# A change to a kernel

A Trainium2 kernel in Tile. Each change is traced through the code before it is run; then its result is given, and at the end why.

## The inputs

From the reference program:

~~~python
D_MODEL = 1024
BATCH = 1
SEQ = 512
DEPTH = 1
CHUNK = 64
EPS = 1e-6
A_HEADS = 8
A_DK = 128
A_DV = 256
CONV_W = 4
B_HEADS = 4
B_DK = 256
B_DV = 512
ROPE_BASE = 10000.0
D_FF = 4 * D_MODEL
A_QK = A_HEADS * A_DK
A_V = A_HEADS * A_DV
B_QK = B_HEADS * B_DK
B_V = B_HEADS * B_DV
IN_SIZES = (A_QK, A_QK, A_V, A_V, A_HEADS, A_HEADS, B_QK, B_QK, B_V, B_V, D_MODEL, D_MODEL)
D_IN = sum(IN_SIZES)
kernel_name = "hybrid_gdn_retention_sandwich_block"
_drawn_inputs = setup_inputs
def setup_inputs(seed: int = 0) -> dict:
    key = jax.random.key(seed)
    ks = jax.random.split(key, 16)
    L = DEPTH
    def nrm(k, shape, fan_in):
        return jax.random.normal(k, shape, jnp.float32) * fan_in ** -0.5
    def gain(k, shape):
        return 1.0 + 0.05 * jax.random.normal(k, shape, jnp.float32)
    x = jax.random.normal(ks[0], (BATCH, SEQ, D_MODEL), jnp.float32)
    dt = jnp.exp(jax.random.uniform(ks[8], (L, A_HEADS), jnp.float32,
                                    minval=math.log(1e-3), maxval=math.log(1e-1)))
    dt_bias = dt + jnp.log(-jnp.expm1(-dt))
    a_log = jnp.log(jax.random.uniform(ks[9], (L, A_HEADS), jnp.float32, minval=1.0, maxval=16.0))
    return {
        "x": x,
        "norm_mix_pre": gain(ks[1], (L, D_MODEL)),
        "norm_mix_post": gain(ks[2], (L, D_MODEL)),
        "norm_mlp_pre": gain(ks[3], (L, D_MODEL)),
        "norm_mlp_post": gain(ks[4], (L, D_MODEL)),
        "w_in": nrm(ks[5], (L, D_MODEL, D_IN), D_MODEL),
        "conv_a": nrm(ks[6], (L, CONV_W, 2 * A_QK + A_V), CONV_W),
        "a_log": a_log,
        "dt_bias": dt_bias,
        "norm_a": gain(ks[7], (L, A_DV)),
        "norm_b": gain(ks[10], (L, B_V)),
        "w_br_a": nrm(ks[11], (L, A_V, D_MODEL), A_V),
        "w_br_b": nrm(ks[12], (L, B_V, D_MODEL), B_V),
        "w_out": nrm(ks[13], (L, D_MODEL, D_MODEL), D_MODEL),
        "w_up": nrm(ks[14], (L, D_MODEL, D_FF), D_MODEL),
        "w_down": nrm(ks[15], (L, D_FF, D_MODEL), D_FF),
    }
def setup_inputs(seed=0):
    import zlib
    import numpy as np
    out = dict(_drawn_inputs(seed))
    spreads = {}
    factors = {}
    for name, (base, spread) in spreads.items():
        noise = np.random.default_rng([zlib.crc32(name.encode()), seed]).standard_normal(out[name].shape)
        drawn = base * np.exp(spread * noise) if base else spread * noise
        out[name] = __import__('jax').numpy.asarray(drawn.astype(out[name].dtype))
    for name, factor in factors.items():
        out[name] = (out[name] * factor).astype(out[name].dtype)
    return out
~~~

## The kernel

This version passes the check below. Parts that the changes do not touch are left out, as marked.

~~~python
import itertools
from contextlib import ExitStack
import numpy as np
import concourse.bass as bass
import concourse.tile as tile
from concourse import mybir
from concourse._compat import with_exitstack
F32 = mybir.dt.float32
F32R = mybir.dt.float32r
I32 = mybir.dt.int32
BF16 = mybir.dt.bfloat16
AF = mybir.ActivationFunctionType
ALU = mybir.AluOpType
PSUM = bass.MemoryType.PSUM
DRAM = bass.MemoryType.DRAM
P = 128
T = 512
D = 1024
EPS = 1e-6
OFF_QA, OFF_KA, OFF_VA, OFF_ZA = 0, 1024, 2048, 4096
OFF_BA = 6144
OFF_QB, OFF_KB, OFF_VB, OFF_GB = 6160, 7184, 8208, 10256
OFF_GA, OFF_GBR = 12304, 13328
DFF = 4096
# ... lines 25 to 49 left out
def hybrid_block_kernel(ctx: ExitStack, tc: tile.TileContext, a: dict, out: bass.AP):
# ... lines 51 to 55 left out
    cp = ctx.enter_context(tc.tile_pool(name="cp", bufs=1))
    ring = ctx.enter_context(tc.tile_pool(name="ring", bufs=3))
# ... lines 58 to 63 left out
    act = ctx.enter_context(tc.tile_pool(name="act", bufs=2))
    sm = ctx.enter_context(tc.tile_pool(name="sm", bufs=2))
    seen, passed = (sm.tile([1, 80], F32, tag=f"mark{i}", name="mark", bufs=1) for i in range(2))
    psm = ctx.enter_context(tc.tile_pool(name="psm", bufs=4, space=PSUM))
    psx = ctx.enter_context(tc.tile_pool(name="psx", bufs=4, space=PSUM))
    dr = ctx.enter_context(tc.tile_pool(name="dr", bufs=2, space=DRAM))
    def mm3(ps, lhs, rhs, first, last):
        lh, ll = lhs
        rh, rl = rhs
        nc.tensor.matmul(ps, lh, rh, start=first, stop=False)
        nc.tensor.matmul(ps, lh, rl, start=False, stop=False)
        return nc.tensor.matmul(ps, ll, rh, start=False, stop=last)
    def weights(src, k0, nk, c0, ncols, keep=None, paced=True):
        n = nk * ncols
        i = next(loads)
        pool, tag = raw_pools[i % len(raw_pools)]
        raw = pool.tile([P, 1024], F32, tag=tag, name="raw", bufs=2)
        load = nc.sync.dma_start(
            raw[:, :n].rearrange("p (k c) -> p k c", k=nk),
            src[k0 * P : (k0 + nk) * P, c0 : c0 + ncols].rearrange("(k p) c -> p k c", p=P),
        )
        copies, adds = trickle.pop(0) if paced and i >= 13 and trickle else ([], [])
        with tc.issue_after(load.ins):
            for copy in copies:
                copy()
        wts = split_weights(raw, n, nk, keep, 200 if i >= 6 else 0, held.get(i))
        for pair in adds:
            accumulate_behind(wts[0][0:1, 0, 0:1], pair)
        return wts
    def accumulate_behind(element, pair):
        k = next(marks)
        nc.scalar.copy(seen[:, k : k + 1], element)
        mark = nc.gpsimd.tensor_copy(passed[:, k : k + 1], seen[:, k : k + 1])
        with tc.issue_after(mark.ins):
            accumulate(*pair)
    def accumulate(dst, src):
        tc.keep_in_program_order(nc.gpsimd.dma_start(dst, src, accum_op=ALU.add))
    def split_weights(raw, n, nk, keep=None, ahead=200, behind=None):
        if keep is None:
            hi = ring.tile([P, 1024], F32R, tag="whi", name="whi")
            lo = ring.tile([P, 1024], F32R, tag="wlo", name="wlo")
# ... lines 105 to 117 left out
    class BlockSums:
        def __init__(self, src, c1, c2, tag, krow0=0):
            def block(kh, c):
                rows = slice((krow0 + 4 * kh) * P, (krow0 + 4 * kh + 4) * P)
                return src[rows, c : c + 512].rearrange("(k p) c -> p k c", p=P)
            self.w12, self.first = block(0, c2), [block(0, c1), block(0, c1), block(1, c2), block(1, c1)]
            self.t = [dr.tile([P, 4, 512], F32, tag=f"{tag}{i}", name="sums", bufs=1) for i in range(4)]
        def copies(self):
            def copy(i, k):
                nc.sync.dma_start(self.t[i][:, k : k + 2, :], self.first[i][:, k : k + 2, :])
            return [lambda i=i, k=k: copy(i, k) for i in (2, 1, 3, 0) for k in (0, 2)]
        def adds(self):
            for i, k in itertools.product((2, 0, 1, 3), (0, 2)):
                src = (self.w12, self.t[2], self.w12, self.t[1])[i]
                yield self.t[i][:, k : k + 2, :], src[:, k : k + 2, :]
        def weights(self, i, ks, keep=None):
            return block_weights(self.t[i - 1][:, 2 * ks : 2 * ks + 2, :], keep)
    def block_weights(block, keep=None):
        n = next(loads)
        pool, tag = raw_pools[n % len(raw_pools)]
        raw = pool.tile([P, 1024], F32, tag=tag, name="raw", bufs=2)
        nc.sync.dma_start(raw.rearrange("p (k c) -> p k c", k=2), block)
        return split_weights(raw, 1024, 2, keep)
    def seven(src, c1, c2, sums, product, temp, out, krow0=0):
        def bank(pool):
            if pool is psx:
                return [psx.tile([P, T], F32, tag="dl", name="dl", bufs=3) for _ in range(2)]
            return [psm.tile([P, T], F32, tag="mm", name="mm") for _ in range(2)]
        def plain(pss, x, kh, c, first):
            for ks in range(2):
                product(pss, x, ks, weights(src, krow0 + 4 * kh + 2 * ks, 2, c, 512, paced=False), first)
        def summed(pss, x, i, first):
            for ks in range(2):
                product(pss, x, ks, sums.weights(i, ks), first)
# ... lines 152 to 176 left out
    def seven_rows(src, c1, c2, sums, product, temp, acc, done, keeps, krow0):
        def bank(pool, tag, bufs):
            return [pool.tile([P, T], F32, tag=tag, name=tag, bufs=bufs) for _ in range(2)]
        def plain(pss, x, kh, c, first):
            for ks in range(2):
                product(pss, x, ks, weights(src, krow0 + 4 * kh + 2 * ks, 2, c, 512, paced=False), first)
        def summed(pss, x, i, first):
            for ks in range(2):
                product(pss, x, ks, sums.weights(i, ks), first)
        def row_by_row(pss, x, i, first, then):
            wts = [sums.weights(i, ks, next(keeps)) for ks in range(2)]
            for t in range(2):
                for ks in range(2):
                    product(pss, x, ks, wts[ks], first, [t])
                then(t)
        def add(th, ch, u, op, rows=range(2)):
            for t in rows:
                dst = acc(2 * th + t, ch)
                nc.vector.tensor_tensor(dst, dst, u[t], op)
# ... lines 196 to 207 left out
        summed(c, "s1", 1, True)
        with tc.high_priority(400):
            add(1, 1, c, ALU.add)
        add(0, 1, u2, ALU.subtract)
        plain(a, "12", 1, c1, False)
        add(0, 0, a, ALU.add)
        plain(c, "s4", 1, c2, False)
        for t in range(2):
            add(0, 1, c, ALU.add, [t])
            done(t, (0, 1))
        add(1, 1, u2, ALU.subtract)
        add(1, 0, u2, ALU.add)
        d = bank(psx, "dl", 3)
        def right(t):
            with tc.high_priority(400):
                add(1, 1, d, ALU.subtract, [t])
        def left(t):
            with tc.high_priority(100):
                add(1, 0, d, ALU.add, [t])
            done(2 + t, (1, 0))
        row_by_row(d, "s3", 3, True, right)
        row_by_row(d, "22", 4, False, left)
    def row_product(quarters):
        pinned = [False]
        def product(pss, x, ks, wts, first, rows=range(2)):
            wh, wl = wts
            xh, xl = quarters[x]
            for t in rows:
                tt = slice(t * P, (t + 1) * P)
                for kk in range(2):
                    k = 2 * ks + kk
                    lhs, rhs = (xh[:, k, tt], xl[:, k, tt]), (wh[:, kk, :], wl[:, kk, :])
                    for i in range(3):
                        m = nc.tensor.matmul(
                            pss[t], lhs[i // 2], rhs[i % 2],
                            start=first and k + i == 0, stop=k + i == 5, skip_group_check=not first,
                        )
                        if pinned[0]:
                            tc.keep_in_program_order(m)
                        pinned[0] = True
        return product
    steps = []
    def feature_major(src, xs, c0, ncols, kts, krow0=0, paced=True):
        nf = ncols // P
        pss = [psm.tile([P, xs[0].shape[2]], F32, tag="mm", name="mm") for _ in range(nf)]
# ... lines 253 to 268 left out
    def token_major(src, lhs, c0, kts, krow0=0):
        pss = [psm.tile([P, T], F32, tag="mm", name="mm") for _ in range(4)]
# ... lines 271 to 284 left out
    def x_tile(kt):
        return [x[:, kt, :] for x in xs]
    def rsqrt(xv, n, name):
        yi = sm.tile([P, n], I32, tag=f"rs_i{n}", name="rs_i")
        y = sm.tile([P, n], F32, tag=f"rs_{name}", name="rs_y")
        t = sm.tile([P, n], F32, tag=f"rs_t{n}", name="rs_t")
        nc.vector.tensor_scalar(yi, xv.bitcast(I32), 1, None, ALU.logical_shift_right)
        nc.vector.tensor_scalar(y.bitcast(I32), yi, -1, 1597463007, ALU.mult, ALU.add)
        for _ in range(3):
            nc.vector.scalar_tensor_tensor(t, y, -0.5, y, ALU.mult, ALU.mult)
            nc.vector.tensor_tensor(t, t, xv, ALU.mult)
            nc.vector.scalar_tensor_tensor(y, t, 1.5, y, ALU.add, ALU.mult)
        return y
    def split_from(ps, hi, lo, scale):
        done = nc.scalar.activation(hi, ps, AF.Copy, scale=scale)
        nc.vector.scalar_tensor_tensor(lo, ps, scale, hi, ALU.mult, ALU.subtract)
        return done
    cmat = cp.tile([P, 3 * P], F32, name="cmat")
    ident, tri = cmat[:, 0:P], cmat[:, P : 2 * P]
    ab = cp.tile([P, 16], F32, name="ab")
    ones = cp.tile([P, P], F32, name="ones")
    nc.vector.memset(ones, 1.0)
    later = cp.tile([P, P], F32R, name="later")
    vecs = cp.tile([P, 18], F32, name="vecs")
    convw = cp.tile([P, P], F32, name="convw")
    na, nb = vecs[:, 0:2], vecs[:, 2:18]
    def transpose(ps, src):
        nc.tensor.transpose(ps, src, ident)
    xs = [act.tile([P, 8, T], F32R, tag="actT", name="actT") for _ in range(2)]
    acc = cp.tile([P, 8, T], F32, name="acc")
    eg = cp.tile([P, 4, 8], F32, name="eg")
    neg_eg = cp.tile([P, 4, 8], F32, name="neg_eg")
    egl = cp.tile([P, 4, 8], F32, name="egl")
    beta = cp.tile([P, 4, 8], F32, name="beta")
    ghi = cp.tile([P, 4, 8], F32, name="ghi")
    glo = cp.tile([P, 4, 8], F32, name="glo")
    def root(v):
        n = v.shape[1]
        y = sm.tile([P, n], F32, tag=f"nr_y{n}", name="nr_y")
        nc.scalar.activation(y, v, AF.Sqrt)
        nc.vector.reciprocal(y, y)
        t = sm.tile([P, n], F32, tag=f"nr_t{n}", name="nr_t")
        nc.vector.scalar_tensor_tensor(t, y, -0.5, y, ALU.mult, ALU.mult)
        nc.vector.tensor_tensor(t, t, v, ALU.mult)
        nc.vector.scalar_tensor_tensor(y, t, 1.5, y, ALU.add, ALU.mult)
        return y
    def inverse_root(s, eps=None, more=None):
        y, r, v = (sm.tile([P, 1], F32, tag=f"ir_{nm}", name="ir") for nm in "yrv")
        if more is None:
            nc.scalar.activation(y, s, AF.Sqrt, bias=eps)
            nc.vector.tensor_scalar(v, s, -0.5, -0.5 * EPS, ALU.mult, ALU.add)
        else:
            nc.vector.tensor_scalar(v, s, -0.5, -0.5 * EPS, ALU.mult, ALU.add)
            nc.scalar.activation(y, v, AF.Sqrt, bias=more, scale=-2.0)
            w = sm.tile([P, 1], F32, tag="ir_w", name="ir")
            nc.vector.scalar_tensor_tensor(w, more, -0.5, v, ALU.mult, ALU.add)
            v = w
        nc.vector.reciprocal(y, y)
        nc.vector.scalar_tensor_tensor(r, y, v, y, ALU.mult, ALU.mult)
        nc.vector.scalar_tensor_tensor(y, r, 1.5, y, ALU.add, ALU.mult)
        return y
    def rows_to_features(xn, t, dst):
        tt = slice(t * P, (t + 1) * P)
        for half in range(2):
            ps = psx.tile([P, 4, P], F32, tag="dl", name="tr", bufs=3)
            for kk in range(4):
                k = half * 4 + kk
                transpose(ps[:, kk, :], xn[:, k * P : (k + 1) * P])
            ks = slice(half * 4, half * 4 + 4)
            nc.scalar.copy(dst[0][:, ks, tt], ps)
            nc.vector.tensor_tensor(dst[1][:, ks, tt], ps, dst[0][:, ks, tt], ALU.subtract)
    with tc.tile_pool(name="xp", bufs=2) as xp:
        one = xp.tile([1, P], F32, name="one", bufs=1)
        nc.vector.memset(one, 1.0)
        warm = xp.tile([P, T], BF16, name="warm", bufs=1)
        nc.vector.memset(warm, 0.0)
        eps = xp.tile([P, 1], F32, name="eps", bufs=1)
        nc.vector.memset(eps, EPS)
        first = xp.tile([1, 1], F32, name="first", bufs=1)
        nc.scalar.activation(first, one[:, 0:1], AF.Sqrt)
        nc.scalar.dma_start(ident, a["c_mat"][:, 0:P])
        wm_in = xp.tile([8, P], F32, name="wm_in", bufs=1)
        nc.scalar.dma_start(wm_in, a["norm_mix_pre"][0].rearrange("(k c) -> k c", c=P))
        pw = psx.tile([P, T], F32, tag="dl", name="dl", bufs=3)
        for _ in range(16):
            nc.tensor.matmul(pw, warm[:, 0:P], warm, start=True, stop=True)
        xts = [xp.tile([P, D], F32, tag="x", name="x", bufs=4) for _ in range(4)]
        wba = xp.tile([P, 8, 16], F32, name="wba", bufs=1)
        def normed(pair):
            for i in range(2):
                x = xts[2 * pair + i]
                junk = xp.tile([P, D], BF16, tag="junk", name="junk")
                s = xp.tile([P, 1], F32, tag="xv", name="xv")
                nc.scalar.activation(junk, x, AF.Square, scale=D**-0.5, accum_out=s)
                y = inverse_root(s, eps)
                for half in range(2):
                    xh = x[:, half * 512 : half * 512 + 512]
                    if half and i:
                        done = nc.scalar.activation(xh, xh, AF.Copy, scale=y)
                    else:
                        nc.vector.tensor_scalar(xh, xh, y, None, ALU.mult)
            return done
        def key_weights(k2):
            return weights(w_in, 2 * k2, 2, OFF_KA, 512)
        def load_rows(pair):
            for t in (2 * pair, 2 * pair + 1):
                nc.sync.dma_start(xts[t], x_d[t * P : (t + 1) * P, :])
        load_rows(0)
        with tc.issue_after(normed(0).ins):
            kept = [key_weights(0)]
        vecs_in = xp.tile([P, P], F32, name="vecs_in")
        nc.vector.memset(vecs_in, 0.0)
        nc.gpsimd.dma_start(vecs_in[0:2, :], a["norm_a"][0].rearrange("(k c) -> k c", c=P))
        nc.gpsimd.dma_start(vecs_in[2:18, :], a["norm_b"][0].rearrange("(k c) -> k c", c=P))
        conv_in = xp.tile([P, P], F32, name="conv_in")
        nc.gpsimd.dma_start(conv_in, a["conv_a"][0].rearrange("t (k c) -> (t k) c", c=P))
        nc.gpsimd.dma_start(ab[:, 0:8], a["a_log"][0].partition_broadcast(P))
        nc.gpsimd.dma_start(ab[:, 8:16], a["dt_bias"][0].partition_broadcast(P))
        wcol = xp.tile([P, 8], F32, name="wcol", bufs=1)
        pv = psx.tile([P, 4, P], F32, tag="dl", name="tr", bufs=3)
        nc.tensor.transpose(pv[:, 0, 0:8], wm_in, ident[0:8, 0:8])
        nc.vector.tensor_copy(wcol, pv[:, 0, 0:8])
        pba = psx.tile([P, 4, P], F32, tag="tr", name="pba", bufs=1).rearrange("p c n -> p (c n)")[0:32, :]
        pk0 = [psm.tile([P, T], F32, tag="mm", name="mm") for _ in range(4)]
        def token_features(pair):
            tt = slice(2 * pair * P, (2 * pair + 2) * P)
            done = []
            for k2 in range(4):
                ps = psx.tile([P, 2, 256], F32, tag="dl", name="tr", bufs=3)
                for kk in range(2):
                    k = 2 * k2 + kk
                    for i in range(2):
                        transpose(ps[:, kk, i * P : (i + 1) * P], xts[2 * pair + i][:, k * P : (k + 1) * P])
                for kk in range(2):
                    k = 2 * k2 + kk
                    done.append(split_from(ps[:, kk, :], xs[0][:, k, tt], xs[1][:, k, tt], wcol[:, k : k + 1]))
            return done
        def beta_decay(pair):
            tt = slice(256 * pair, 256 * pair + 256)
            for kt in range(8):
                for i in range(2):
                    nc.tensor.matmul(
                        pba[:, tt], wba2[:, kt, :], xs[i][:, kt, tt],
                        start=pair + kt + i == 0, stop=kt + i == 8, skip_group_check=pair == 1,
                    )
        def first_keys(k2, wts, pairs):
            for f, pair, kk in itertools.product(range(4), pairs, range(2)):
                tt = slice(256 * pair, 256 * pair + 256)
                fs = slice(f * P, (f + 1) * P)
                kt = 2 * k2 + kk
                for i in range(3):
                    nc.tensor.matmul(
                        pk0[f][:, tt], wts[i // 2][:, kk, fs], xs[i % 2][:, kt, tt],
                        start=pair + kt + i == 0, stop=kt + i == 9, skip_group_check=pair == 1,
                    )
        turned = token_features(0)
        with tc.issue_after(turned[3].ins):
            kept.append(key_weights(1))
        load_rows(1)
        nc.sync.dma_start(wba, w_in[:, OFF_BA : OFF_BA + 16].rearrange("(k p) c -> p k c", p=P))
        nc.sync.dma_start(cmat[:, P : 3 * P], a["c_mat"][:, P : 3 * P])
        wba2 = xp.tile([P, 8, 32], F32R, name="wba2", bufs=1)
        with tc.issue_after(turned[7].ins):
            nc.scalar.copy(wba2[:, :, 0:16], wba)
        nc.vector.tensor_tensor(wba2[:, :, 16:32], wba, wba2[:, :, 0:16], ALU.subtract)
        first_keys(0, kept[0], [0])
        normed(1)
        token_features(1)
        pv = psx.tile([P, 4, P], F32, tag="dl", name="tr", bufs=3)
        transpose(pv[:, 0, :], vecs_in)
        nc.vector.tensor_copy(vecs, pv[:, 0, 0:18])
        transpose(pv[:, 1, :], conv_in)
        nc.vector.tensor_scalar(convw, pv[:, 1, :], 0.5, None, ALU.mult)
        nc.scalar.copy(later, cmat[:, 2 * P : 3 * P])
        first_keys(1, kept[1], [0])
# ... lines 460 to 463 left out
        baT = xp.tile([32, T], F32, tag="baT", name="baT")
        nc.scalar.copy(baT, pba)
        pb = psx.tile([P, 4, P], F32, tag="dl", name="tr", bufs=3)
        for c in range(4):
            nc.tensor.transpose(pb[:, c, 0:32], baT[:, c * P : (c + 1) * P], ident[0:32, 0:32])
        ba = xp.tile([P, 4, 16], F32, tag="ba", name="ba")
# ... lines 470 to 474 left out
        z = xp.tile([P, 4, 8], F32, tag="sp_z", name="sp_z")
        dt_b = ab[:, 8:16].unsqueeze(1).to_broadcast([P, 4, 8])
        nc.vector.tensor_tensor(z, ba[:, :, 8:16], dt_b, ALU.add)
        e = xp.tile([P, 4, 8], F32, tag="sp_e", name="sp_e")
        nc.vector.scalar_tensor_tensor(e, z, -1.0, z, ALU.mult, ALU.max)
        nc.scalar.activation(e, e, AF.Exp, scale=-1.0)
        u = xp.tile([P, 4, 8], F32, tag="sp_u", name="sp_u")
        nc.vector.tensor_scalar(u, e, 1.0, None, ALU.add)
        lnu = xp.tile([P, 4, 8], F32, tag="sp_l", name="sp_l")
        nc.scalar.activation(lnu, u, AF.Ln)
        um1 = xp.tile([P, 4, 8], F32, tag="sp_m", name="sp_m")
# ... lines 486 to 490 left out
        ea = xp.tile([P, 8], F32, tag="sp_a", name="sp_a")
        tc.keep_in_program_order(nc.scalar.activation(ea, ab[:, 0:8], AF.Exp))
        g = xp.tile([P, 4, 8], F32, tag="sp_g", name="sp_g")
# ... lines 494 to 496 left out
        ghr = xp.tile([P, 4, 8], F32R, tag="sp_h", name="sp_h")
# ... lines 498 to 500 left out
        pg = psx.tile([P, 4, P], F32, tag="tr", name="tr", bufs=1)
# ... lines 502 to 510 left out
    def silu_rows(pss, zz):
        for t in range(4):
            th = zz[:, t, :]
            nc.scalar.activation(th, pss[t], AF.Tanh, scale=0.5)
            nc.vector.scalar_tensor_tensor(th, th, 1.0, pss[t], ALU.add, ALU.mult)
    def gate_rows(zz, o_t):
        for t in range(4):
            for ap, rs, cs in o_t(t):
                nc.vector.scalar_tensor_tensor(ap, ap, rs, zz[:, t, cs], ALU.mult, ALU.mult)
    def gated_features(o_t, norms):
        og = [act.tile([P, 4, T], F32R, tag="og", name="og") for _ in range(2)]
        for f in range(4):
            ps = psx.tile([P, 4, P], F32, tag="tr", name="tr", bufs=1)
            for t in range(4):
                transpose(ps[:, t, :], o_t.feature(t, f))
            split_from(ps.rearrange("p t c -> p (t c)"), og[0][:, f, :], og[1][:, f, :], norms(f))
        return og
    def branch_partial(w, og, krow0, paced=True):
        for half in range(2):
            yield half, feature_major(w, og, half * 512, 512, 4, krow0, paced)
    class Rows:
        def __init__(self, rows, feature):
            self.rows, self.feature = rows, feature
        def __call__(self, t):
            return self.rows(t)
    def conv_silu(ps, ch, dst, pool):
        raw = padded[next(convs) % 2]
        y = pool.tile([P, T], F32, tag="c_y", name="c_y", bufs=2)
        th = raw[:, 3 : T + 3]
        nc.scalar.copy(raw[:, 3 : T + 3], ps)
        def tap(j):
            return convw[:, j * 32 + ch : j * 32 + ch + 1]
        nc.scalar.activation(y, ps, AF.Copy, scale=tap(3))
# ... lines 544 to 550 left out
    def to_tokens(src):
        pt = psx.tile([P, 4, P], F32, tag="tr", name="tr", bufs=1)
        for c in range(4):
            transpose(pt[:, c, :], src[:, c * P : (c + 1) * P])
        return pt
    def sum_squares(pt, dst, junk):
        for c in range(4):
            nc.scalar.activation(junk[:, 0:P], pt[:, c, :], AF.Square, accum_out=dst[:, c : c + 1])
    def decays(h, pool, tag="dt", bufs=1):
        pd = psx.tile([P, T], F32, tag="dl", name="dl", bufs=3)
        for src in (ghi, glo):
            tg = pool.tile([P, 4, P], F32R, tag="tg", name="tg", bufs=2)
            for c in range(4):
                nc.scalar.activation(tg[:, c, :], tri, AF.Copy, scale=src[:, c, h : h + 1])
            nc.tensor.matmul(pd, later, tg.rearrange("p c n -> p (c n)"), start=src is ghi, stop=src is glo)
        dt = pool.tile([P, 4, P], F32, tag=tag, name="dt", bufs=bufs)
        nc.scalar.activation(dt, pd.rearrange("p (c n) -> p c n", c=4), AF.Exp)
        return dt
    def ya_partial(g2, og):
        for half, pss in branch_partial(w_br[0], og, 4 * g2, g2 < 3):
            for f in range(4):
                dst = acc[:, half * 4 + f, :]
                if g2 == 0:
                    nc.scalar.copy(dst, pss[f])
                else:
                    added = nc.vector.tensor_tensor(dst, dst, pss[f], ALU.add)
        return added if g2 else None
    with tc.tile_pool(name="pa", bufs=1) as pa:
        kf = pa.tile([P, 8, T], F32, name="kf")
        kd = pa.tile([P, 32, P], F32, name="kd")
        rt = pa.tile([P, 32, P], F32, name="rt")
        rinv = pa.tile([P, 32], F32, name="rinv")
        br = pa.tile([P, 32], F32, name="br")
        mt = acc.rearrange("p k t -> p (k t)").rearrange("p (n c) -> p n c", c=P)
        nc.gpsimd.memset(rt, 0.0)
        dt_d = dr.tile([8, P, 4, P], F32, tag="dt", name="dt_d", bufs=1)
        def keys(g4, pool, pss=None):
            ssk = pool.tile([P, 16], F32, tag="ssk", name="ssk")
            ns = slice(16 * g4, 16 * g4 + 16)
            pss = pss or feature_major(w_in, xs, OFF_KA + g4 * 512, 512, 8)
            for i in range(4):
# ... lines 592 to 594 left out
                junk = pool.tile([P, 256], BF16, tag="junk", name="junk")
# ... lines 596 to 605 left out
            for i in range(4):
                h = 4 * g4 + i
                dt = decays(h, pool, "st", 2)
                pk = psx.tile([P, 4, P], F32, tag="dl", name="dl", bufs=3)
# ... lines 610 to 620 left out
        def base_inverse(pool):
            scr_m, scr_r, scr_t = (dr.tile([4, 32, 1024], F32, tag=f"scr{i}", name="scr", bufs=1) for i in range(3))
# ... lines 623 to 625 left out
            mrb = act.tile([P, 2, 1024], F32, tag="og", name="mrb")
# ... lines 627 to 630 left out
            tmp = pool.tile([P, 256], F32, tag="vn", name="tmp")
# ... lines 632 to 650 left out
        def double_blocks(pool, scr_r, m0):
            rn = pool.tile([P, 8, 64], F32, tag="tg", name="rn", bufs=2)
# ... lines 653 to 659 left out
            def bank(w):
                ps = psx.tile([P, T], F32, tag="dl", name="dl", bufs=3)
                return ps[:, : 8 * w].rearrange("p (n c) -> p n c", n=8)
            pairs = [(slice(b, b + 32), slice(b + 32, b + 64)) for b in (0, 64)]
            ns = slice(m0, m0 + 8)
            y = pool.tile([P, 8, 64], F32, tag="vn", name="y")
# ... lines 666 to 690 left out
        def values(g2, pool):
            h0 = 2 * g2
            vt = pool.tile([P, 2, 4, 256], F32, tag="vt", name="vt", bufs=2)
# ... lines 694 to 704 left out
        def queries(g2, vt, pool):
            h0 = 2 * g2
            qf = pool.tile([P, 2, T], F32, tag="qf", name="qf", bufs=2)
            at = pool.tile([P, 8, P], F32, tag="at", name="at")
            ssq = pool.tile([P, 8], F32, tag="ssq", name="ssq", bufs=2)
            pss = feature_major(w_in, xs, OFF_QA + h0 * P, 256, 8)
            for hh in range(2):
                h = h0 + hh
                conv_silu(pss[hh], h, qf[:, hh, :], pool)
                junk = pool.tile([P, 256], BF16, tag="junk", name="junk")
                sum_squares(to_tokens(qf[:, hh, :]), ssq[:, 4 * hh : 4 * hh + 4], junk)
                dt = pool.tile([P, 4, P], F32, tag="dt", name="dt")
                nc.gpsimd.dma_start(dt, dt_d[h])
                pk = psx.tile([P, 4, P], F32, tag="dl", name="dl", bufs=3)
# ... lines 719 to 726 left out
            rq = pool.tile([P, 8], F32, tag="rq", name="rq", bufs=2)
            nc.vector.tensor_scalar(rq, rsqrt(ssq, 8, "q"), float(P) ** -0.5, None, ALU.mult)
            return vt, qf, at, rq
        def recurrence(g2, vq, pool):
            vt, qf, at, rq = vq
            h0 = 2 * g2
            sso = pool.tile([P, 8], F32, tag="sso", name="sso")
            state = None
            def bank():
                return psx.tile([P, 2, 256], F32, tag="dl", name="dl", bufs=3)
            for c in range(4):
# ... lines 738 to 752 left out
                vn = pool.tile([P, 2, 256], F32, tag="vn", name="vn")
# ... lines 754 to 756 left out
                if c < 3:
# ... lines 758 to 760 left out
                    state = pool.tile([P, 2, 256], F32, tag="st", name="st", bufs=2)
# ... lines 762 to 784 left out
                for hh in range(2):
                    junk = sm.tile([P, 416], BF16, tag="junk", name="junk", bufs=1)[:, :256]
# ... lines 787 to 791 left out
            v = pool.tile([P, 8], F32, tag="ov", name="ov")
# ... lines 793 to 795 left out
            rstd = pool.tile([P, 8], F32, tag="rstd", name="rstd", bufs=2)
# ... lines 797 to 804 left out
        def gate_values(g2, pool):
            pss = token_major(w_in, x_tile, OFF_ZA + g2 * 512, 8)
            if g2:
                zz = pool.tile([P, 4, T], F32, tag="zz", name="zz")
            else:
                zz = act.tile([P, 4, T], F32, tag="og", name="zz")
            silu_rows(pss, zz)
            return zz
# ... lines 813 to 824 left out
        with tc.tile_pool(name="pa2", bufs=1) as pa2:
            padded = [pa2.tile([P, T + 27], F32, name=f"c_raw{i}") for i in range(2)]
# ... lines 827 to 856 left out
    with tc.tile_pool(name="pb", bufs=1) as pb_:
        rope = pb_.tile([P, 2, T], F32, name="rope")
# ... lines 859 to 865 left out
        for pair, copy in zip(pairs[0], copies[1]):
# ... lines 867 to 871 left out
        for pair, copy in zip(pairs[2], copies[3]):
            trickle.extend([([], [pair]), ([copy], [])])
        trickle.extend(([], [pair]) for pair in pairs[3])
        ya_d = dr.tile([P, 8, T], F32, tag="ya", name="ya_d", bufs=1)
        def tmp(name):
            return pb_.tile([P, T], F32, tag="tm", name=name, bufs=8)
        def quarter(kh, th):
            return [x[:, 4 * kh : 4 * kh + 4, 256 * th : 256 * th + 256] for x in xs]
        quarters = {"11": quarter(0, 0), "12": quarter(1, 0), "22": quarter(1, 1)}
        def feature_sums():
            full = [pb_.tile([P, 2, 4, 256], F32, tag=f"vr{i}", name="full") for i in range(2)]
# ... lines 883 to 890 left out
            for i, a in enumerate((a22, a11, a21, a12)):
                s = pb_.tile([P, 2, 4, 256], F32R, tag=f"xs{i}", name="xsum")
# ... lines 893 to 896 left out
            def out(th, ch, ps, u=None, op=None):
                for t in range(2):
                    row = 2 * th + t
                    if ch:
                        nc.vector.tensor_tensor(g[:, row, :], ps[t], u[t], op)
                        out2(row)
                    elif u is None:
                        out1(row, ps[t])
                    else:
                        nc.vector.tensor_tensor(u[t], ps[t], u[t], op)
                        out1(row, u[t])
            seven(w_in, c1, c2, sums, row_product(quarters), lambda name: [tmp(name) for _ in range(2)], out)
        def rotary(pss, dst):
            r = [tmp("ro") for _ in range(4)]
            nc.vector.tensor_tensor(r[0], pss[0], cos, ALU.mult)
            nc.vector.tensor_tensor(r[2], pss[0], sin, ALU.mult)
            nc.vector.tensor_tensor(r[1], pss[1], sin, ALU.mult)
            nc.vector.tensor_tensor(r[3], pss[1], cos, ALU.mult)
            nc.vector.tensor_tensor(r[0], r[0], r[1], ALU.subtract)
            nc.vector.tensor_tensor(r[2], r[2], r[3], ALU.add)
            for i in range(2):
                nc.scalar.copy(dst[0][:, i, :], r[2 * i])
                nc.vector.tensor_tensor(dst[1][:, i, :], r[2 * i], dst[0][:, i, :], ALU.subtract)
        def scores(h, between=lambda: None):
            dec = pb_.tile([P, T], F32, tag="dec", name="dec")
            nc.gpsimd.dma_start(dec, a["c_decay"][h])
            qs, ks = (pb_.tile([P, 2, 2, T], F32R, tag=nm, name=nm) for nm in ("qr", "kr"))
# ... lines 924 to 928 left out
            for i in range(4):
                t0 = min(i * P, 256)
                n = T - t0
                ps = psx.tile([P, T], F32, tag="dl", name="dl", bufs=3)
# ... lines 933 to 943 left out
                sh, sl = (pb_.tile([P, n2], F32R, tag=f"s{i}{j}", name="s") for j in range(2))
# ... lines 945 to 950 left out
        def outputs(h, scs):
            vs = [pb_.tile([P, 4, T], F32R, tag=f"vr{i}", name="vr") for i in range(2)]
            gs = pb_.tile([P, 4, T], F32, tag="kr", name="gs")
            def value(t, p):
                nc.scalar.copy(vs[0][:, t, :], p)
                nc.vector.tensor_tensor(vs[1][:, t, :], p, vs[0][:, t, :], ALU.subtract)
            def gate(t):
                g = gs[:, t, :]
                th = tmp("g_t")
                nc.scalar.activation(th, g, AF.Tanh, scale=0.5)
                nc.vector.scalar_tensor_tensor(g, th, 1.0, g, ALU.add, ALU.mult)
            values_and_gates(vg_sums[h], OFF_VB + h * 512, OFF_GB + h * 512, gs, value, gate)
            o = pb_.tile([P, 4, T], F32, tag="qr", name="o")
            ss = pb_.tile([P, 4], F32, tag="oss", name="oss")
            for j in range(4):
                ps = psx.tile([P, T], F32, tag="dl", name="dl", bufs=3)
# ... lines 967 to 979 left out
            v = pb_.tile([P, 4], F32, tag="ov", name="ov")
            nc.vector.tensor_scalar(v, ss, 1.0 / 512, EPS, ALU.mult, ALU.add)
            rstd = pb_.tile([P, 4], F32, tag="rstd", name="rstd")
# ... lines 983 to 988 left out
        def gate_product(off, half):
            return feature_major(w_in, xs, off + half * 512, 512, 8)
        turned = [prev]
        def turn(h, rows):
            turned[0] = gated_features(rows, lambda f: nb[:, 4 * h + f : 4 * h + f + 1])
# ... lines 994 to 1019 left out
        for half in range(2):
            ya.append(pb_.tile([P, 4, T], F32, tag=f"xs{2 + half}", name="ya"))
            nc.gpsimd.dma_start(ya[half], ya_d[:, half * 4 : half * 4 + 4, :])
        for half in range(2):
# ... lines 1024 to 1027 left out
            tbt = pb_.tile([P, 4, T], F32, tag=f"xs{half}", name="tb")
# ... lines 1029 to 1036 left out
        mix = [act.tile([P, 8, T], F32R, tag="actT", name="actT") for _ in range(2)]
        for half, pss in branch_partial(w_br[1], prev, 12):
# ... lines 1039 to 1046 left out
    with tc.tile_pool(name="pm", bufs=1) as pm:
        def broadcast_row(vec, tag):
            w = pm.tile([P, D], F32, tag=tag, name=tag)
            nc.gpsimd.dma_start(w, vec.partition_broadcast(P))
            return w
        def features(tag):
            w = pm.tile([P, 2, 4, 256], F32R, tag=tag, name="fsum")
            return [w[:, 0], w[:, 1]]
        wpost = broadcast_row(a["norm_mix_post"][0], "post")
        wmlp = broadcast_row(a["norm_mlp_pre"][0], "fr1")
        x2 = acc.rearrange("p k t -> p (k t)").rearrange("p (t d) -> p t d", t=4)
        x2_d = dr.tile([2, P, D], F32, tag="x2", name="x2_d", bufs=1)
        hn = [pm.tile([P, 8, T], F32R, tag=f"hn{i}", name="hn") for i in range(2)]
        def row_tiles(src, lhs, krow0, keeps, done):
            kept = {}
            for tiles in ((0, 1), (2,), (3,)):
                pss = [[psm.tile([P, T], F32, tag="mm", name="mm") for _ in range(2)] for _ in tiles]
                def product(i, half, kt):
                    wh, wl = kept[kt]
                    xh, xl = lhs(kt)
                    tt = slice(tiles[i] * P, (tiles[i] + 1) * P)
                    hs = slice(half * 512, half * 512 + 512)
                    mm3(pss[i][half], (xh[:, tt], xl[:, tt]), (wh[:, 0, hs], wl[:, 0, hs]), kt == 0, kt == 7)
                if len(tiles) == 2:
                    for kt in range(8):
                        if kt == 6 and len(raw_pools) == 1:
                            raw_pools.append((pm, "raw"))
                        kept[kt] = weights(src, krow0 + kt, 1, 0, D, keeps(kt), paced=False)
                        for i in range(2):
                            for half in range(2):
                                product(i, half, kt)
                else:
                    for half in range(2):
                        for kt in range(8):
                            product(0, half, kt)
                for i, t in enumerate(tiles):
                    done(t, pss[i])
        hss = [slice(half * 512, half * 512 + 512) for half in range(2)]
        def norm_halves(parts, order=(0, 1)):
            ss = sm.tile([P, 2], F32, tag="nh_s", name="nh_s")
            for half in order:
                p, then = parts[half]
                junk = pm.tile([P, 512], BF16, tag="junk", name="junk", bufs=2)
                nc.scalar.activation(junk, p, AF.Square, scale=D**-0.5, accum_out=ss[:, half : half + 1])
                then(half)
            s1, s2 = (ss[:, half : half + 1] for half in order)
            return inverse_root(s1, more=s2)
        def add_normed(x, parts, w, fw, order=(0, 1)):
            def weigh(half):
                nc.vector.tensor_tensor(fw[:, hss[half]], parts[half], w[:, hss[half]], ALU.mult)
            y = norm_halves([(p, weigh) for p in parts], order)
            for half in range(2):
                xh = x[:, hss[half]]
                nc.vector.scalar_tensor_tensor(xh, fw[:, hss[half]], y, xh, ALU.mult, ALU.add)
        for t in range(4):
            nc.gpsimd.dma_start(x2[:, t, :], x_d[t * P : (t + 1) * P, :])
        def keep_pair(w):
            w = w.rearrange("p k t -> p (k t)")
            return w[:, 0:1024], w[:, 1024:2048]
        keeps = [None] * 3
        keeps += [keep_pair(act.tile([P, 4, T], F32R, tag="og", name="keep")) for _ in range(2)]
        keeps += [keep_pair(pm.tile([P, 4, T], F32R, tag=f"fs{i}", name="keep")) for i in range(3)]
        def mix_done(t, ps):
            xn = pm.tile([P, D], F32, tag="ym", name="fw", bufs=2)
            add_normed(x2[:, t, :], ps, wpost, xn)
            y = norm_halves([(x2[:, t, hs], lambda half: None) for hs in hss])
            for half in range(2):
                hs = hss[half]
                nc.vector.scalar_tensor_tensor(xn[:, hs], x2[:, t, hs], y, wmlp[:, hs], ALU.mult, ALU.mult)
            rows_to_features(xn, t, hn)
            nc.gpsimd.dma_start(out[0, t * P : (t + 1) * P, :] if t < 2 else x2_d[t - 2], x2[:, t, :])
# ... lines 1118 to 1123 left out
        )
        facc = x2
        wpost = broadcast_row(a["norm_mlp_post"][0], "post")
        def ff_up(grp):
            fr = [pm.tile([P, 4, T], F32, tag=f"fr{half}", name="fr") for half in range(2)]
            q11 = act.tile([P, 2, 4, 256], F32R, tag="og", name="q11")
            q1 = act.tile([P, 2, 4, T], F32R, tag="actT", name="q1")
            for half in range(2):
                c0 = grp * 1024 + half * 512
                for tt in [slice(0, 256), slice(256, 512)] if grp + half == 0 else [slice(0, T)]:
                    pss = feature_major(w_up, [h[:, :, tt] for h in hn], c0, 512, 8)
                    for f in range(4):
# ... lines 1136 to 1152 left out
        def ff_sums(fr, quarters):
            a11, a21 = fr[0][:, :, 0:256], fr[0][:, :, 256:512]
            a12, a22 = fr[1][:, :, 0:256], fr[1][:, :, 256:512]
            nc.vector.tensor_tensor(a22, a21, a22, ALU.subtract)
            nc.vector.tensor_tensor(a21, a11, a21, ALU.subtract)
            nc.vector.tensor_tensor(a11, a22, a11, ALU.subtract)
            nc.vector.tensor_tensor(a12, a12, a11, ALU.add)
            for i, x in ((1, a11), (0, a22), (2, a21), (3, a12)):
                s = features(f"fs{i}")
                nc.scalar.copy(s[0], x)
                nc.vector.tensor_tensor(s[1], x, s[0], ALU.subtract)
                quarters[f"s{i + 1}"] = s
        def pair_of(name):
            pair = pm.tile([P, 2, T], F32, tag="ym", name=name, bufs=2)
            return [pair[:, i, :] for i in range(2)]
        def ff_down(grp, quarters):
            def out(th, ch, ps, u=None, op=None):
                for t in range(2):
                    dst = facc[:, 2 * th + t, hss[ch]]
                    if grp == 0:
                        if u is None:
                            nc.scalar.copy(dst, ps[t])
                        else:
                            nc.vector.tensor_tensor(dst, ps[t], u[t], op)
                    else:
                        nc.vector.tensor_tensor(dst, dst, ps[t], ALU.add)
                        if u is not None:
                            nc.vector.tensor_tensor(dst, dst, u[t], op)
# ... lines 1181 to 1188 left out
        xr = pm.tile([P, 2, D], F32, tag="hn0", name="xr")
        fws = act.tile([P, 4, D], F32, tag="actT", name="fws")
        spare = pm.tile([P, 8, T], F32R, tag="hn1", name="keep")
        spare = [spare[:, 4 * i : 4 * i + 4, :] for i in range(2)]
        spare += [pm.tile([P, 4, T], F32R, tag=f"fr{i}", name="keep") for i in range(2)]
        for t in (2, 3):
            nc.gpsimd.dma_start(xr[:, t - 2, :], x2_d[t - 2])
        def ff_done(t, order):
            fw = fws[:, t, :]
            def weigh(half):
                if t > 1:
                    hs = hss[half]
                    nc.vector.tensor_tensor(fw[:, hs], facc[:, t, hs], wpost[:, hs], ALU.mult)
            y = norm_halves([(facc[:, t, hs], weigh) for hs in hss], order)
            rows = out[0, t * P : (t + 1) * P, :]
            if t < 2:
                nc.vector.scalar_tensor_tensor(fw, facc[:, t, :], y, wpost, ALU.mult, ALU.mult)
                accumulate(rows, fw)
                return
            parts = hss if t == 3 else [slice(0, D)]
            for k, hs in enumerate(parts):
                xh = xr[:, t - 2, hs]
                nc.vector.scalar_tensor_tensor(xh, fw[:, hs], y, xh, ALU.mult, ALU.add)
                eng = nc.scalar if k else nc.sync
                eng.dma_start(rows[:, hs], xh)
        seven_rows(
            w_down, 0, 512, down_sums[3], row_product(made[3][1]), pair_of,
            lambda row, ch: facc[:, row, hss[ch]], ff_done,
            iter([keep_pair(w) for w in spare]), 24,
        )
_INS = [
    "x", "norm_mix_pre", "norm_mix_post", "norm_mlp_pre", "norm_mlp_post", "w_in", "conv_a", "a_log",
    "dt_bias", "norm_a", "norm_b", "w_br_a", "w_br_b", "w_out", "w_up", "w_down",
]
def kernel(**inputs):
# ... lines 1224 to 1229 left out
    for name, v in given.items():
        arrays[f"in_{name}_dram"] = v
        aps[name] = nc.dram_tensor(
            f"in_{name}_dram", v.shape, mybir.dt.from_np(v.dtype), kind="ExternalInput"
        ).ap()
    out = nc.dram_tensor("out_0_dram", (1, T, D), F32, kind="ExternalOutput").ap()
# ... lines 1236 to 1240 left out
~~~

## The check

Each version is built for the chip and then run in the instruction-level simulator with its race detector on. The run must end, and the outputs must be finite and agree with the reference within bounds. A version can fail by a data race, a semaphore race, a deadlock, NaN or inf, wrong values, a read of memory that it has not written, or a refusal by the build. The simulator fills memory that was never written with NaN and refuses most reads of bytes that still belong to an earlier tile. Tile gives a tile its slot at its first write; tiles of one tag take their slots in the order in which the code first writes them, while other ready work may be reordered; a deadlock over slots is found when the kernel is built.

## Change 1, to the kernel above

~~~diff
--- before.py
+++ after.py
@@ -1114,7 +1114,7 @@
                 hs = hss[half]
                 nc.vector.scalar_tensor_tensor(xn[:, hs], x2[:, t, hs], y, wmlp[:, hs], ALU.mult, ALU.mult)
             rows_to_features(xn, t, hn)
-            nc.gpsimd.dma_start(out[0, t * P : (t + 1) * P, :] if t < 2 else x2_d[t - 2], x2[:, t, :])
+            nc.gpsimd.dma_start(out[0, t * P : (t + 1) * P, :] if t < 3 else x2_d[t - 2], x2[:, t, :])
         row_tiles(
             w_out,
             lambda kt: (mix[0][:, kt, :], mix[1][:, kt, :]),
@@ -1196,12 +1196,12 @@
         def ff_done(t, order):
             fw = fws[:, t, :]
             def weigh(half):
-                if t > 1:
+                if t > 2:
                     hs = hss[half]
                     nc.vector.tensor_tensor(fw[:, hs], facc[:, t, hs], wpost[:, hs], ALU.mult)
             y = norm_halves([(facc[:, t, hs], weigh) for hs in hss], order)
             rows = out[0, t * P : (t + 1) * P, :]
-            if t < 2:
+            if t < 3:
                 nc.vector.scalar_tensor_tensor(fw, facc[:, t, :], y, wpost, ALU.mult, ALU.mult)
                 accumulate(rows, fw)
                 return
~~~

### Trace

1. The diff, in order.
 - Hunk 1, `mix_done`: the destination of the gpsimd store of `x2[:, t, :]` switches at `t < 3` instead of `t < 2`. It touches `out[0, 256:384, :]` and DRAM tile `x2_d` (tag "x2", shape [2, 128, 1024]), block 0.
 - Hunk 2a, `weigh` in `ff_done`: the multiply into `fw` runs only for t = 3. It touches `fws[:, 2, :]`.
 - Hunk 2b: the accumulating branch now covers t = 2. It touches `fws[:, 2, :]`, `out[0, 256:384, :]` and, by its early return, `xr[:, 0, :]`.

2. Hunk 1 by hand. `row_tiles` calls `done(t, pss[i])` for tiles (0, 1), (2,), (3,). At t=0 the store goes to rows 0:128 and at t=1 to rows 128:256, both as before. At t=2 it now goes to rows 256:384 of `out`, and the expression `x2_d[t - 2]` is not evaluated. At t=3 it goes to `x2_d[1]`. Source and destination are both [128, 1024] F32, so no cast is involved. `x2_d[0]` has lost its store.

3. Hunk 2a: does t=2 still get its `fw` before use? With `t > 2` false, `weigh` does nothing for t=2. The taken branch writes all of it: `scalar_tensor_tensor(fw, facc[:, t, :], y, wpost, ALU.mult, ALU.mult)`. That covers 1024 columns, as both halves of `weigh` did. `y` is [128, 1] and all tensor operands are in SBUF. The write of `fws[:, 2, :]` comes before `accumulate(rows, fw)`, so this closes.

4. Hunk 2b: is the value right? The residual for row 2 is in `out[0, 256:384, :]` from step 2, and the branch adds `facc * y * wpost`. The old path computed `fw * y + xr`, the same sum up to rounding. `facc = x2` aliases the SBUF source of the residual, but the store of `x2[:, 2, :]` is a tracked read, so a later write to `facc[:, 2, :]` waits for it.

5. Could the accumulate race the plain store on the same rows? `accumulate` is `nc.gpsimd.dma_start(dst, src, accum_op=ALU.add)`. Accumulating needs SWDGE, which gpsimd is. The Trainium skill's DMA page says two DMAs on one queue are not ordered and that an accumulate must wait for the earlier semaphore. Here both accesses name `out` through tracked access patterns, and the wait comes from Tile's dependency on those bytes, as rows 0:256 need too. No other printed line writes rows 256:384: the `eng.dma_start(rows[:, hs], xh)` path is now reached only for t=3, with rows 384:512. No duplicate destination element appears.

6. Is `ff_done(2)` called after `facc` row 2 is complete? In `seven_rows`, `right(0)` adds into (1,1) and `left(0)` adds into (1,0) before `done(2 + t, (1, 0))`. Both chunks of row 2 are updated before the norm reads them. Lines 196 to 207 are left out; the printed tail keeps its order.

7. What still reads `x2_d`? The loop before `ff_done` is unchanged: `for t in (2, 3): nc.gpsimd.dma_start(xr[:, t - 2, :], x2_d[t - 2])`. At t=2 it reads `x2_d[0]`, 512 KiB of DRAM, into `xr[:, 0, :]`. At t=3 it reads `x2_d[1]`, which was written at t=3 of `mix_done`.

8. Who writes `x2_d[0]` now? The tile is created by `dr.tile([2, P, D], F32, tag="x2", name="x2_d", bufs=1)`, and its only printed writer was the store in `mix_done`. For t=0, 1, 2 that store goes to `out`; only t=3 reaches `x2_d`, at index 1. The arguments at 1118 to 1123 and lines 1181 to 1188 are left out, and nothing printed suggests a writer there. So the DMA reads never-written bytes, on every schedule.

9. Does the load vanish because its result is unused? `ff_done(2)` returns before `xh = xr[:, t - 2, hs]`, so no compute instruction and no output takes `xr[:, 0, :]`. The DMA is still issued, since a plain Python loop emits it and no condition guards it. The NaN fill would land in `xr` row block 0 and go no further, so the output would be finite. The fault is the read itself.

10. Weighing. The arithmetic, the `fws` write and the accumulate close. The certain fault is the leftover load of `x2_d[0]`, unwritten since hunk 1. It should be met at that DMA, as a read of memory that was never written, before any output value is judged. What remains open is whether a copy whose result is unused is refused; if it is not, the values would agree and the version would pass.

Verdict before the run: it reads memory that it has not written, or goes out of bounds (chance of passing: 14 in 100).

### Result

The version produced NaN or inf.

~~~text
NonfiniteError: x2_d_8292 has 131072 nan elements, 100%
~~~

## Trying a fix

Steps 7 and 8 found this fault: `x2_d_8292` is the DRAM tile `x2_d`, and its 131072 nan elements are 128 × 1024, the block `x2_d[0]` that hunk 1 left unwritten while the load at t=2 still reads it. The load for row tile 2 has to go.

~~~diff
--- before.py
+++ after.py
@@ -1192,6 +1192,5 @@
         spare = [spare[:, 4 * i : 4 * i + 4, :] for i in range(2)]
         spare += [pm.tile([P, 4, T], F32R, tag=f"fr{i}", name="keep") for i in range(2)]
-        for t in (2, 3):
-            nc.gpsimd.dma_start(xr[:, t - 2, :], x2_d[t - 2])
+        nc.gpsimd.dma_start(xr[:, 1, :], x2_d[1])
         def ff_done(t, order):
             fw = fws[:, t, :]
~~~

The only remaining load reads `x2_d[1]`, which `mix_done` stores at t=3, and `xr[:, 1, :]` is the only block that `ff_done` still uses. Block 0 of both tiles is neither written nor read. The new risks are a check that looks at the whole tile `x2_d` rather than the bytes read, and a changed schedule around the accumulate into rows 256:384. Both look small against the removed read. Chance of passing: 88 in 100.

The patched version passed the check.

The run confirms that the leftover load was the fault and that the accumulate for t = 2 passes; the patched version was not run on a chip. The patch cures the fault and gives up no part of the change. "has to go" is too strong: a second store into `x2_d[0]` would also give the load written bytes. Block 0 of `x2_d` and of `xr`, and the `else [slice(0, D)]` arm, are left unused and could be trimmed.

## Why change 1 failed

The rule comes from the section on the check and the message: memory that was never written holds NaN, and a DMA that reads it stops the run even when nothing uses the copy. Before the change, `t < 2` in `mix_done` sent the t = 2 store to block 0, which gave the load its writer, and `ff_done(2)` then used the loaded rows.

On a chip the failing version would load stale DRAM bytes into `xr[:, 0, :]`. `ff_done(2)` returns before reading them, so by the printed code no output is harmed and only the checker objects (not run).

The trace in hindsight. The cause was reached in steps 7 and 8. The check reported it as NaN elements in `x2_d`, not as a refused read. The count of 512 KiB in step 7 holds: 131072 elements of 4 bytes.

The result settles the doubt in step 10: a copy whose result is unused still stops the run. It also bears out step 8, which had rested on left-out lines for the absence of another writer. The failing run showed nothing about the value in step 4 or about the accumulate in step 5. The patched version keeps the accumulate for t = 2 and passes, which supports the value of row tile 2 and the order of the accumulate after the plain store, in the simulator.

To carry over. When a change moves a store of one loop trip to another buffer, list every read of the old buffer and check that each block read still has a writer. A load whose result is no longer used still counts for the checker.
